# A change to a kernel

A Trainium2 kernel in Tile for eight cores. Each change is traced through the code before it is run; then its result is given, and at the end why.

## The inputs

From the reference program:

~~~python
D_MODEL = 1024
BATCH = 1
SEQ = 256
DEPTH = 1
CHUNK = 64
N_META = 16
D_MIX = D_MODEL
A_WIDTH = D_MIX // 2
A_HEAD_DIM = 64
A_HEADS = A_WIDTH // (2 * A_HEAD_DIM)
B_WIDTH = D_MIX - A_WIDTH
B_KEY_DIM = 128
B_VAL_DIM = 128
B_HEADS = B_WIDTH // B_VAL_DIM
ROPE_THETA = 10000.0
Q_BLOCK = 128
A_QK = A_HEADS * 2 * A_HEAD_DIM
A_V = A_HEADS * 2 * A_HEAD_DIM
B_QF = B_HEADS * B_KEY_DIM
B_IG = B_HEADS * B_VAL_DIM
IN_SPLITS = (A_QK, A_QK, A_V, B_QF, B_QF, B_IG, B_IG)
D_IN = A_QK * 2 + A_V + B_QF * 2 + B_IG * 2
N_EXPERTS = 32
TOP_K = 4
D_EXPERT = D_MODEL
SWIGLU_ALPHA = 1.702
SWIGLU_LIMIT = 7.0
EXPERT_BLOCK = 256
DEEPNORM_ALPHA = (2 * DEPTH) ** 0.25
DEEPNORM_BETA = (8 * DEPTH) ** -0.25
LN_EPS = 1e-5
RMS_EPS = 1e-5
kernel_name = 'hybrid_diffattn_hgrn2_moe_block'
_drawn_inputs = setup_float32
def setup_float32(seed: int = 0) -> dict:
    key = jax.random.key(0)
    ks = jax.random.split(key, 24)
    f32 = jnp.float32
    nrm = lambda k, s: jax.random.normal(k, s, f32)
    return {
        'x': nrm(ks[0], (BATCH, SEQ, D_MODEL)),
        'meta_tokens': nrm(ks[1], (N_META, D_MODEL)),
        'ln_emb_g': 1.0 + 0.02 * nrm(ks[2], (D_MODEL,)),
        'ln_emb_b': 0.02 * nrm(ks[3], (D_MODEL,)),
        'w_in': nrm(ks[4], (DEPTH, D_MODEL, D_IN)) * D_MODEL ** -0.5,
        'lambda_q1': 0.1 * nrm(ks[5], (DEPTH, A_HEAD_DIM)),
        'lambda_k1': 0.1 * nrm(ks[6], (DEPTH, A_HEAD_DIM)),
        'lambda_q2': 0.1 * nrm(ks[7], (DEPTH, A_HEAD_DIM)),
        'lambda_k2': 0.1 * nrm(ks[8], (DEPTH, A_HEAD_DIM)),
        'subln_g': 1.0 + 0.02 * nrm(ks[9], (DEPTH, 2 * A_HEAD_DIM)),
        'hgrn_lb_table': 0.5 * nrm(ks[10], (DEPTH + 1, B_QF)),
        'hgrn_norm_g': 1.0 + 0.02 * nrm(ks[11], (DEPTH, B_VAL_DIM)),
        'w_out': nrm(ks[12], (DEPTH, D_MIX, D_MODEL)) * (D_MIX ** -0.5) * DEEPNORM_BETA,
        'ln1_g': 1.0 + 0.02 * nrm(ks[13], (DEPTH, D_MODEL)),
        'ln1_b': 0.02 * nrm(ks[14], (DEPTH, D_MODEL)),
        'w_router': nrm(ks[15], (DEPTH, D_MODEL, N_EXPERTS)) * D_MODEL ** -0.5,
        'b_router': 0.01 * nrm(ks[16], (DEPTH, N_EXPERTS)),
        'w_gate_up': nrm(ks[17], (DEPTH, N_EXPERTS, D_MODEL, 2 * D_EXPERT)) * D_MODEL ** -0.5,
        'b_gate_up': 0.01 * nrm(ks[18], (DEPTH, N_EXPERTS, 2 * D_EXPERT)),
        'w_down': nrm(ks[19], (DEPTH, N_EXPERTS, D_EXPERT, D_MODEL)) * (D_EXPERT ** -0.5) * DEEPNORM_BETA,
        'b_down': 0.01 * nrm(ks[20], (DEPTH, N_EXPERTS, D_MODEL)),
        'ln2_g': 1.0 + 0.02 * nrm(ks[21], (DEPTH, D_MODEL)),
        'ln2_b': 0.02 * nrm(ks[22], (DEPTH, D_MODEL)),
    }
def setup_float32(seed=0):
    import zlib
    import numpy as np
    out = dict(_drawn_inputs(seed))
    spreads = {}
    factors = {'lambda_q1': 8.0,
     'subln_g': 3.368,
     'hgrn_lb_table': 2.848,
     'hgrn_norm_g': 4.573,
     'b_router': 3.047,
     'b_gate_up': 8.0,
     'b_down': 8.0,
     'ln2_g': 2.745,
     'ln2_b': 2.828}
    for name, (base, spread) in spreads.items():
        noise = np.random.default_rng([zlib.crc32(name.encode()), seed]).standard_normal(out[name].shape)
        drawn = base * np.exp(spread * noise) if base else spread * noise
        out[name] = jnp.asarray(drawn.astype(out[name].dtype))
    for name, factor in factors.items():
        out[name] = (out[name] * factor).astype(out[name].dtype)
    return out
def setup_inputs():
    return {k: jnp.asarray(v).astype(jnp.bfloat16) for k, v in setup_float32(0).items()}
~~~

## The kernel

This version passes the check below. Parts that the changes do not touch are left out, as marked.

~~~python
import numpy as np
import ml_dtypes
import concourse.bass as bass
import concourse.tile as tile
from concourse import mybir
# ... lines 6 to 15 stand in the diff
G8 = [list(range(8))]
ALL = ("core_a", "core_b", "hbm")
def input_shard_spec():
    return {
        "w_gate_up": (None, ALL, None, None),
        "b_gate_up": (None, ALL, None),
        "w_down": (None, ALL, None, None),
        "b_down": (None, ALL, None),
    }
def _consts():
    P = 128
    ident = np.eye(P, dtype=np.float32)
    rot = np.zeros((P, P), np.float32)
    for m in range(P):
        if m % 64 < 32:
            rot[m + 32, m] = -1.0
        else:
            rot[m - 32, m] = 1.0
    ut = np.triu(np.ones((P, P), np.float32), 1)
    ones = np.ones((P, P), np.float32)
    sel1 = np.zeros((P, 32), np.float32)
    for r in range(8):
        for p in range(16):
            sel1[r * 16 + p, (r % 2) * 16 + p] = 1.0
    sel2 = np.zeros((P, 2, 32), np.float32)
    for r in range(8):
        for p in range(16):
            for j in range(2):
                sel2[r * 16 + p, j, j * 16 + p] = 1.0
    lev = np.zeros((P, 8, P), np.float32)
    for i, m in enumerate((64, 32, 16, 8, 4, 2, 1)):
        for s in range(P):
            for t in range(P):
                if s // (2 * m) == t // (2 * m) and s % (2 * m) < m <= t % (2 * m):
                    lev[s, i, t] = 1.0
    lev[:, 7, :] = np.eye(P)
    iota = np.tile(np.arange(1, CAP + 1, dtype=np.float32)[None], (P, 1))
# ... lines 53 to 59 stand in the diff
        o += p.shape[1]
# ... lines 61 to 69 stand in the diff
        pos = np.concatenate([np.arange(16), oth, own, own]).astype(np.float32)
        ang = pos[None, :] * inv[:, None]
        ang = np.tile(ang, (4, 1))
        rope[j, :, 0] = np.cos(ang)
        rope[j, :, 1] = np.sin(ang)
# ... lines 75 to 104 stand in the diff
            return pool.tile(list(shape), dtype, name=name, tag=tag, bufs=bufs)
# ... lines 106 to 180 stand in the diff
            nc.scalar.activation(out=dst, in_=dst, func=AF.Exp, scale=-0.5)
        def ln_stats(src, p, name):
            st = sb([p, 2, 6], F32, name + "st")
            mv = sb([p, 2], F32, name + "mv")
            rs = sb([p, 1], F32, name + "rs")
            for i in range(2):
                nc.vector.bn_stats(out=st[:, i, :], in_=src[:, i * 512 : (i + 1) * 512])
# ... lines 188 to 237 stand in the diff
        nc.vector.tensor_scalar(out=lbe[:], in0=lbd[:], scalar1=43.0, scalar2=None, op0=A.min)
        nc.scalar.activation(out=lbe[:], in_=lbe[:], func=AF.Exp)
        lb1 = sb([128, 1], F32, "lb1")
        nc.vector.tensor_scalar(out=lb1[:], in0=lbe[:], scalar1=1.0, scalar2=None, op0=A.add)
        lb = sb([128, 1], F32, "lb")
        nc.vector.reciprocal(out=lb[:], in_=lb1[:])
# ... lines 244 to 266 stand in the diff
        nc.vector.tensor_mul(out=GS[:], in0=zq[:, 128:256], in1=SZ[:, 400:528])
        onesf = sb([128, 272], F32, "onesf")
        nc.gpsimd.memset(onesf[:], 1.0)
        B = sb([128, 272], F32, "B")
        nc.vector.tensor_tensor_scan(out=B[:], data0=onesf[:], data1=LF[:], initial=0.0, op0=A.mult, op1=A.add)
        DD = sb([128, 8, 128], F32, "DD")
        nc.gpsimd.memset(DD[:, 7, :], 0.0)
        Bo = B[:, OWN]
        for i, m in enumerate((64, 32, 16, 8, 4, 2, 1)):
            nb = 128 // (2 * m)
            b3 = Bo.rearrange("p (n w) -> p n w", w=2 * m)
            nc.vector.tensor_sub(
                out=DD[:, i, :].rearrange("p (n w) -> p n w", w=2 * m),
                in0=b3,
                in1=b3[:, :, m - 1 : m].to_broadcast([128, nb, 2 * m]),
            )
        nc.vector.scalar_tensor_tensor(out=DD[:, 0:7], in0=DD[:, 0:7], scalar=-1.0, in1=DD[:, 0:7], op0=A.mult, op1=A.min)
        EE = sb([128, 8, 128], BF, "EE")
        nc.scalar.activation(out=EE[:], in_=DD[:], func=AF.Exp)
        QE = sb([128, 8, 128], BF, "QE")
        KE = sb([128, 8, 128], BF, "KE")
        nc.vector.tensor_mul(out=QE[:], in0=EE[:], in1=QB[:].unsqueeze(1).to_broadcast([128, 8, 128]))
# ... lines 289 to 298 left out
        AS = sb([128, 8, 128], BF, "AS")
        for half in range(2):
            sp = ps()
            for i in range(4):
                l = half * 4 + i
                nc.tensor.matmul(sp[:, i * 128 : (i + 1) * 128], lhsT=KE[:, l, :], rhs=QE[:, l, :], start=True, stop=True)
            nc.vector.tensor_mul(
                out=AS[:, half * 4 : half * 4 + 4, :],
                in0=sp[:].rearrange("p (l t) -> p l t", l=4),
                in1=lev[:, half * 4 : half * 4 + 4, :],
            )
        sp = ps()
# ... lines 311 to 313 left out
        nc.scalar.copy(out=AP_[:, 0, :], in_=sp[:, 0:128])
        nc.scalar.copy(out=AP_[:16, 1, :], in_=sp[:16, 128:256])
        oB = ps()
        for l in range(8):
            nc.tensor.matmul(oB[:, 0:128], lhsT=AS[:, l, :], rhs=vi[:, 1, 1, :], start=(l == 0), stop=False)
        nc.tensor.matmul(oB[:, 0:128], lhsT=AP_[:, 0, :], rhs=vi[:, 0, 1, :], start=False, stop=False)
        nc.tensor.matmul(oB[:, 0:128], lhsT=AP_[:16, 1, :], rhs=vim[:, 1, :], start=False, stop=True)
        lp = sb([128, 2, 64], F32, "lp")
        nc.vector.tensor_mul(out=lp[:], in0=lamt[:, 0:4:2, :], in1=lamt[:, 1:4:2, :])
        ls = sb([128, 2], F32, "ls")
        nc.vector.reduce_sum(out=ls[:], in_=lp[:], axis=X)
        nc.scalar.activation(out=ls[:], in_=ls[:], func=AF.Exp)
# ... lines 326 to 331 stand in the diff
        nc.tensor.matmul(rp[:, 0:400], lhsT=rot, rhs=kqb[:], start=True, stop=True)
        r1 = sb([128, 400], F32, "r1")
        nc.vector.tensor_mul(out=r1[:], in0=kq[:, 0:400], in1=rope[:, 0, :])
        r2 = sb([128, 400], F32, "r2")
        nc.vector.tensor_mul(out=r2[:], in0=rp[:, 0:400], in1=rope[:, 1, :])
# ... lines 337 to 340 left out
        for m in range(2):
            sl = slice(m * 64, m * 64 + 64)
# ... lines 343 to 346 left out
        for m in range(2):
            s = ps()
            nc.tensor.matmul(s[:, 0:272], lhsT=qr[:, m, :], rhs=kr[:], start=True, stop=False)
            nc.tensor.matmul(s[:, 0:272], lhsT=mq, rhs=mk[:], start=False, stop=True)
            nc.vector.tensor_reduce(out=mx[:, m : m + 1], in_=s[:, 0:272], axis=X, op=A.max)
            nc.vector.tensor_scalar(out=mx[:, m : m + 1], in0=mx[:, m : m + 1], scalar1=-0.125, scalar2=None, op0=A.mult)
            nc.scalar.activation(out=ex[:, m, :], in_=s[:, 0:272], func=AF.Exp, scale=0.125, bias=mx[:, m : m + 1], accum_out=sm[:, m : m + 1])
# ... lines 354 to 370 left out
        nc.tensor.matmul(oA[:, 0:128], lhsT=aT[:16, 2, :], rhs=vim[:, 0, :], start=False, stop=True)
# ... lines 372 to 375 left out
        rsqrt(ss[:], ss[:], 1.0 / 128.0)
        yt = sb([128, 2, 128], BF, "yt")
        nc.vector.tensor_scalar(out=yt[:, 0, :], in0=oA[:, 0:128], scalar1=ss[:, 0:1], scalar2=None, op0=A.mult)
        nc.vector.scalar_tensor_tensor(out=yt[:, 1, :], in0=oB[:, 0:128], scalar=ss[:, 1:2], in1=GS[:], op0=A.mult, op1=A.mult)
        py = ps(BF, (128, 1024))
        for i in range(2):
            nc.tensor.transpose(py[:, i * 128 : (i + 1) * 128], yt[:, i, :], ident)
        yT = sb([128, 2, 128], BF, "yT")
        nc.vector.tensor_scalar(out=yT[:, 0, :], in0=py[:, 0:128], scalar1=vT[:, 16:17], scalar2=0.8, op0=A.mult, op1=A.mult)
        nc.vector.tensor_scalar(out=yT[:, 1, :], in0=py[:, 128:256], scalar1=vT[:, 17:18], scalar2=None, op0=A.mult)
        mixp = sb([128, D], BF, "mixp")
        for n in range(2):
            pm = ps()
            for i in range(2):
                nc.tensor.matmul(pm[:], lhsT=yT[:, i, :], rhs=wo[:, i, n * 512 : (n + 1) * 512], start=(i == 0), stop=(i == 1))
            if n == 0:
# ... lines 392 to 402 stand in the diff
            cc.wait_inc(cc.sems[0], inc, acquire=[mixr[:]])
        ep_cm.__exit__(None, None, None)
# ... lines 405 to 433 stand in the diff
        nc.vector.max(out=v8[:], in_=lg[:])
        nmx = sb([32, 1], F32, "nmx")
        nc.vector.tensor_scalar(out=nmx[:], in0=v8[:, 0:1], scalar1=-1.0, scalar2=None, op0=A.mult)
        eg = sb([32, 32], F32, "eg")
        nc.scalar.activation(out=eg[:], in_=lg[:], func=AF.Exp, bias=nmx[:])
        gt = sb([32, 32], F32, "gt")
        gs = sb([32, 1], F32, "gs")
        nc.vector.scalar_tensor_tensor(out=gt[:], in0=lg[:], scalar=v8[:, 3:4], in1=eg[:], op0=A.is_ge, op1=A.mult, accum_out=gs[:])
        nc.vector.reciprocal(out=gs[:], in_=gs[:])
        nc.vector.tensor_scalar(out=gt[:], in0=gt[:], scalar1=gs[:], scalar2=None, op0=A.mult)
        h1a = sb([128, 2, D], BF, "h1a")
        ga = sb([128, 2, 4], F32, "ga")
# ... lines 446 to 452 stand in the diff
                inc += cc.remote_dma_broadcast_einops(ga[:, j, :], gt[j * 16 : (j + 1) * 16, :], remote_sem=cc.sems[1], rearrange="R p (S e) -> S (R p) e")
            cc.wait_inc(cc.sems[1], inc, acquire=[ga[:]])
        sel = sb([128, 8], BF, "sel")
        gaf = ga[:].rearrange("p j e -> p (j e)")
        nc.vector.tensor_scalar(out=sel[:], in0=gaf, scalar1=0.0, scalar2=None, op0=A.is_gt)
        pp_ = ps()
        nc.tensor.matmul(pp_[:, 0:8], lhsT=ut, rhs=sel[:], start=True, stop=False)
        nc.tensor.matmul(pp_[:, 4:8], lhsT=ones, rhs=sel[:, 0:4], start=False, stop=True)
        pos = sb([128, 8], F32, "pos")
        nc.vector.scalar_tensor_tensor(out=pos[:], in0=pp_[:, 0:8], scalar=1.0, in1=sel[:], op0=A.add, op1=A.mult)
        Pm = sb([128, 8, CAP], BF, "Pm")
        nc.vector.tensor_tensor(
            out=Pm[:],
            in0=iota.unsqueeze(1).to_broadcast([128, 8, CAP]),
            in1=pos[:].unsqueeze(2).to_broadcast([128, 8, CAP]),
            op=A.is_equal,
        )
        Pg = sb([128, 8, CAP], BF, "Pg")
        nc.vector.tensor_mul(out=Pg[:], in0=Pm[:], in1=gaf.unsqueeze(2).to_broadcast([128, 8, CAP]))
        xeT = sb([128, 8, 4 * CAP], BF, "xeT")
        for k in range(8):
# ... lines 474 to 482 left out
            if k % 2 == 0:
                nc.scalar.copy(out=xeT[:, k, :], in_=px[:, 0 : 4 * CAP])
            else:
                nc.vector.tensor_copy(out=xeT[:, k, :], in_=px[:, 0 : 4 * CAP])
        PgT = sb([CAP, 2, 4, 128], BF, "PgT")
        pg = ps(BF, (128, 1024))
        for j in range(2):
            for e in range(4):
                nc.tensor.transpose(pg[:CAP, (j * 4 + e) * 128 : (j * 4 + e + 1) * 128], Pg[:, j * 4 + e, :], ident)
        nc.vector.tensor_copy(out=PgT[:].rearrange("p j q t -> p (j q t)"), in_=pg[:CAP, :])
        gab = sb([128, 8], BF, "gab")
        nc.vector.tensor_copy(out=gab[:], in_=gaf)
        pgt = ps(BF, (128, 1024))
        for j in range(2):
            nc.tensor.transpose(pgt[:4, j * 128 : (j + 1) * 128], gab[:, j * 4 : (j + 1) * 4], ident)
        gaT = sb([4, 2, 128], BF, "gaT")
        nc.vector.tensor_copy(out=gaT[:].rearrange("p j t -> p (j t)"), in_=pgt[:4, 0:256])
        pb = ps(BF, (128, 1024))
        nc.tensor.transpose(pb[:, 0:32], bgr[:, 0:256:2], ident[0:32, 0:32])
# ... lines 502 to 541 stand in the diff
                for f in range(8):
                    nc.tensor.matmul(py_[:CAP, :], lhsT=ac[:, f, :], rhs=wdn[e][:, f, n * 512 : (n + 1) * 512], start=(f == 0), stop=(f == 7))
                if n == 0:
                    nc.scalar.copy(out=y[:, 0:512], in_=py_[:CAP, :])
# ... lines 546 to 587 stand in the diff
        lp_cm.__exit__(None, None, None)
~~~

## The check

Each version is built for the chip and then run in the instruction-level simulator with its race detector on. The run must end, and the outputs must be finite and agree with the reference within bounds. A version can fail by a data race, a semaphore race, a deadlock, NaN or inf, wrong values, a read of memory that it has not written, or a refusal by the build. The simulator fills memory that was never written with NaN and refuses most reads of bytes that still belong to an earlier tile. Tile gives a tile its slot at its first write; tiles of one tag take their slots in the order in which the code first writes them, while other ready work may be reordered; a deadlock over slots is found when the kernel is built.

## Change 1, to the kernel above

~~~diff
--- before.py
+++ after.py
@@ -6,10 +6,11 @@
 F32 = mybir.dt.float32
 BF = mybir.dt.bfloat16
 A = mybir.AluOpType
+SYNC = mybir.DependencyInfo(mybir.DependencyClass.Sync, mybir.DependencyReason.DATA)
 AF = mybir.ActivationFunctionType
 X = mybir.AxisListType.X
 D = 1024
-CAP = 96
+CAP = 128
 NW = 6
 ALPHA = 2.0 ** 0.25
 EPS = 1e-5
@@ -53,7 +54,9 @@
     mq = np.zeros((P, P), np.float32)
     mq[0, :] = 1.0
     mq[1, :64] = 1.0
-    parts = [ident, rot, ut, ones, sel1, sel2.reshape(P, 64), iota, mq, lev.reshape(P, 1024)]
+    b4 = 0.25 * (np.arange(P)[:, None] % 32 == np.arange(P)[None, :] % 32)
+    q4 = 1.0 * (np.arange(P)[:, None] == np.arange(P)[None, :] // 32)
+    parts = [ident, rot, ut, ones, sel1, sel2.reshape(P, 64), iota, mq, b4, q4, lev.reshape(P, 1024)]
     offs, o = [], 0
     for p in parts:
         offs.append(o)
@@ -61,9 +64,9 @@
     return np.concatenate(parts, axis=1).astype(ml_dtypes.bfloat16), offs
 def _dyn_consts():
     inv = 1.0 / (10000.0 ** (np.arange(0, 64, 2, dtype=np.float32) / 64.0))
-    rope = np.zeros((2, 128, 2, 400), np.float32)
-    km = np.zeros((2, 2, 272), np.float32)
-    flag = np.zeros((2, 128, 1), np.float32)
+    tab = np.zeros((2, 128, 1074), np.float32)
+    rope = tab[:, :, 0:800].reshape(2, 128, 2, 400)
+    km = tab[:, :, 800:1072]
     for j in range(2):
         own = 16 + j * 128 + np.arange(128)
         oth = 16 + (1 - j) * 128 + np.arange(128)
@@ -75,30 +78,30 @@
         if j == 0:
             km[j, 0, 16:144] = -30000.0
         km[j, 1, 144 + 64:] = -30000.0
-        flag[j] = float(j)
-    return rope.astype(ml_dtypes.bfloat16), km.astype(ml_dtypes.bfloat16), flag
+        tab[j, :, 0:800] = rope[j].reshape(128, 800)
+        tab[j, :, 1072:] = 43.0 if j else -100.0
+    return tab.astype(ml_dtypes.bfloat16)
 def kernel(tc: tile.TileContext, ins: dict, outs: list) -> None:
     nc = tc.nc
     out = outs[0]
     spid = nc.sync.partition_id()
     hh = nc.sync.snap(spid // 2)
     jj = nc.sync.snap(spid % 2)
+    gpid = nc.gpsimd.partition_id()
     cnp, co = _consts()
-    ropenp, kmnp, flagnp = _dyn_consts()
+    dnp = _dyn_consts()
     c_d = nc.inline_tensor(cnp, name="cst")
-    rope_d = nc.inline_tensor(ropenp, name="ropet")
-    km_d = nc.inline_tensor(kmnp, name="kmt")
-    flag_d = nc.inline_tensor(flagnp, name="flagt")
+    dyn_d = nc.inline_tensor(dnp, name="dynt")
     with tc.sbuf_pool(name="cp", bufs=1) as cp, tc.sbuf_pool(name="wp", bufs=1) as wp, tc.psum_pool(name="pp", bufs=1) as pp:
         ep_cm = tc.sbuf_pool(name="ep", bufs=1)
         ep = ep_cm.__enter__()
         cur = [ep]
         def ps(dtype=F32, shape=(128, 512)):
             return pp.tile(list(shape), dtype, name="ps", tag="ps", bufs=8)
-        PERSIST = {"epsb", "cst", "gb", "hr", "h1", "mixr", "h1a", "ga", "fr", "oa", "vec", "vT", "flag", "wr", "br", "bgr", "bdn", "idf", "wrf"}
-        TAGS = {"xt": ("a", 2), "xn": ("a", 2), "DD": ("a", 2)}
-        for nm in ("xm", "xnm", "NZ", "EZ", "CZ", "SZ", "EE", "QE", "KE", "AS"):
-            TAGS[nm] = ("b", 5)
+        PERSIST = {"epsb", "cst", "gln", "hr", "h1", "mixr", "h1a", "ga", "fr", "oa", "vT", "wr", "br", "bgr", "bdn", "b4f", "wrf", "idf", "ah1"}
+        TAGS = {"xnm": ("c", 1), "DD": ("c", 1), "xm": ("d", 1), "EE": ("d", 1)}
+        for nm in ("NZ", "EZ", "CZ", "SZ", "QE", "KE", "AS"):
+            TAGS[nm] = ("b", 4)
         def sb(shape, dtype, name):
             tag, bufs = TAGS.get(name, (name, 1))
             pool = cp if name in PERSIST else cur[0]
@@ -106,75 +109,81 @@
         x = ins["x"][0]
         xt = sb([128, 2, D], BF, "xt")
         xm = sb([16, D], BF, "xm")
+        cst = sb([128, cnp.shape[1]], BF, "cst")
+        vec = sb([16, 128], BF, "vec")
+        vec2 = sb([4, 128], BF, "vec2")
+        wi = sb([128, 8, 7, 128], BF, "wi")
+        dyn = sb([128, 1074], BF, "dyn")
+        wo = sb([128, 2, D], BF, "wo")
+        nc.scalar.dma_start(out=xm[:], in_=ins["meta_tokens"][:, :])
+        nc.scalar.dma_start(out=vec[0:8, :], in_=ins["ln_emb_g"][:].rearrange("(a b) -> a b", b=128))
+        nc.scalar.dma_start(out=vec[8:16, :], in_=ins["ln_emb_b"][:].rearrange("(a b) -> a b", b=128))
+        nc.scalar.dma_start(out=cst[:, 0:256], in_=c_d[:, 0:256])
         nc.sync.dma_start(out=xt[:, 1, :], in_=x[bass.ds(jj * 128, 128), :])
         nc.sync.dma_start(out=xt[:, 0, :], in_=x[bass.ds((1 - jj) * 128, 128), :])
-        nc.scalar.dma_start(out=xm[:], in_=ins["meta_tokens"][:, :])
-        cst = sb([128, cnp.shape[1]], BF, "cst")
-        nc.scalar.dma_start(out=cst[:], in_=c_d[:, :])
-        wi = sb([128, 8, 7, 128], BF, "wi")
         w_in = ins["w_in"][0].rearrange("(k p) (g c) -> p k g c", p=128, c=512)
         for k in range(8):
             nc.sync.dma_start(out=wi[:, k], in_=w_in[:, k, :, bass.ds(hh * 128, 128)])
-        vec = sb([22, 128], BF, "vec")
-        nc.scalar.dma_start(out=vec[0:8, :], in_=ins["ln_emb_g"][:].rearrange("(a b) -> a b", b=128))
-        nc.scalar.dma_start(out=vec[8:16, :], in_=ins["ln_emb_b"][:].rearrange("(a b) -> a b", b=128))
-        nc.scalar.dma_start(out=vec[16:17, :], in_=ins["subln_g"][:, :])
-        nc.scalar.dma_start(out=vec[17:18, :], in_=ins["hgrn_norm_g"][:, :])
-        nc.sync.dma_start(out=vec[18:20, :], in_=ins["hgrn_lb_table"][:, bass.ds(hh * 128, 128)])
-        flag = sb([128, 1], F32, "flag")
-        nc.sync.dma_start(out=flag[:], in_=flag_d[jj, :, :])
-        rope = sb([128, 2, 400], BF, "rope")
-        nc.sync.dma_start(out=rope[:], in_=rope_d[jj, :, :, :])
-        mk = sb([128, 272], BF, "mk")
-        nc.gpsimd.memset(mk[:], 0.0)
-        nc.sync.dma_start(out=mk[0:2, :], in_=km_d[jj, :, :])
+            if k == 3:
+                nc.sync.dma_start(out=vec2[2:4, :], in_=ins["hgrn_lb_table"][:, bass.ds(hh * 128, 128)])
+                nc.sync.dma_start(out=dyn[:], in_=dyn_d[jj, :, :])
+        nc.gpsimd.dma_start(out=vec2[0:1, :], in_=ins["subln_g"][:, :])
+        nc.gpsimd.dma_start(out=vec2[1:2, :], in_=ins["hgrn_norm_g"][:, :])
         lamt = sb([128, 4, 64], BF, "lamt")
         for i, nm in enumerate(("lambda_q1", "lambda_k1", "lambda_q2", "lambda_k2")):
-            nc.scalar.dma_start(out=lamt[:, i, :], in_=ins[nm][0].partition_broadcast(128))
-        wo = sb([128, 2, D], BF, "wo")
+            nc.gpsimd.dma_start(out=lamt[:, i, :], in_=ins[nm][0].partition_broadcast(128))
+        nc.gpsimd.dma_start(out=cst[:, 256:], in_=c_d[:, 256:])
         nc.sync.dma_start(out=wo[:, 0, :], in_=ins["w_out"][0, bass.ds(hh * 128, 128), :])
         nc.sync.dma_start(out=wo[:, 1, :], in_=ins["w_out"][0, bass.ds(hh * 128 + 512, 128), :])
-        xr = sb([32, D], BF, "xr")
-        nc.sync.dma_start(out=xr[0:16, :], in_=x[bass.ds(spid * 16, 16), :])
-        nc.sync.dma_start(out=xr[16:32, :], in_=x[bass.ds(spid * 16 + 128, 16), :])
-        gb = sb([32, 4, D], BF, "gb")
-        ge = sb([32, 2, D], BF, "ge")
-        for i, nm in enumerate(("ln_emb_g", "ln_emb_b")):
-            nc.scalar.dma_start(out=ge[:, i, :], in_=ins[nm][:].partition_broadcast(32))
-        for i, nm in enumerate(("ln1_g", "ln1_b", "ln2_g", "ln2_b")):
-            nc.scalar.dma_start(out=gb[:, i, :], in_=ins[nm][0].partition_broadcast(32))
+        xr = sb([128, 256], BF, "xr")
+        for j in range(2):
+            for q in range(4):
+                nc.gpsimd.dma_start(out=xr[q * 32 + j * 16 : q * 32 + j * 16 + 16, :], in_=x[bass.ds(gpid * 16 + j * 128, 16), q * 256 : (q + 1) * 256])
+        gq = sb([4, 6, 256], BF, "gq")
+        for i, nm in enumerate(("ln_emb_g", "ln_emb_b", "ln1_g", "ln1_b", "ln2_g", "ln2_b")):
+            v = ins[nm][:] if i < 2 else ins[nm][0]
+            nc.gpsimd.dma_start(out=gq[:, i, :], in_=v.rearrange("(q f) -> q f", q=4))
         wr = sb([128, 8, 32], BF, "wr")
-        nc.scalar.dma_start(out=wr[:], in_=ins["w_router"][0].rearrange("(k p) e -> p k e", p=128))
+        nc.gpsimd.dma_start(out=wr[:], in_=ins["w_router"][0].rearrange("(k p) e -> p k e", p=128))
         br = sb([32, 32], BF, "br")
-        nc.scalar.dma_start(out=br[:], in_=ins["b_router"][0].partition_broadcast(32))
+        nc.gpsimd.dma_start(out=br[:], in_=ins["b_router"][0].partition_broadcast(32))
         bgr = sb([32, 256], BF, "bgr")
-        nc.scalar.dma_start(out=bgr[:], in_=ins["b_gate_up"][0].rearrange("e (m c) -> (e m) c", c=256))
+        nc.gpsimd.dma_start(out=bgr[:], in_=ins["b_gate_up"][0].rearrange("e (m c) -> (e m) c", c=256))
         bdn = sb([4, D], BF, "bdn")
-        nc.scalar.dma_start(out=bdn[:], in_=ins["b_down"][0])
+        nc.gpsimd.dma_start(out=bdn[:], in_=ins["b_down"][0])
         wgu, wdn = [], []
         wg_src, wd_src = ins["w_gate_up"][0], ins["w_down"][0]
+        wq = []
+        def wload(dst, src):
+            d = nc.sync.dma_start(out=dst, in_=src)
+            if len(wq) >= 3:
+                tc.add_manual_dep(d.ins, wq[-3].ins.name, SYNC, reason="bound the queue ahead of the exchanges")
+            wq.append(d)
         for e in range(4):
             halves = []
             src = wg_src[e].rearrange("(k p) c -> p k c", p=128)
             for hf in range(2):
                 t = wp.tile([128, 4, 2048], BF, name="w", tag="w", bufs=NW)
-                for k in range(0, 4, 2):
-                    nc.sync.dma_start(out=t[:, k : k + 2], in_=src[:, hf * 4 + k : hf * 4 + k + 2])
+                for k in range(4):
+                    wload(t[:, k], src[:, hf * 4 + k])
                 halves.append(t)
             wgu.append(halves)
             t = wp.tile([128, 8, 1024], BF, name="w", tag="w", bufs=NW)
             src = wd_src[e].rearrange("(k p) c -> p k c", p=128)
-            for k in range(0, 8, 4):
-                nc.sync.dma_start(out=t[:, k : k + 4], in_=src[:, k : k + 4])
+            for k in range(0, 8, 2):
+                wload(t[:, k : k + 2], src[:, k : k + 2])
             wdn.append(t)
         def c(i, n):
             return cst[:, co[i] : co[i] + n]
         ident, rot, ut, ones = c(0, 128), c(1, 128), c(2, 128), c(3, 128)
-        sel1, iota, mq = c(4, 32), c(6, CAP), c(7, 128)
+        sel1, iota, mq, b4, q4 = c(4, 32), c(6, CAP), c(7, 128), c(8, 128), c(9, 128)
         sel2 = c(5, 64).rearrange("p (j m) -> p j m", j=2)
-        lev = c(8, 1024).rearrange("p (l t) -> p l t", l=8)
+        rope = dyn[:, 0:800].rearrange("p (a b) -> p a b", a=2)
+        mk = dyn[:, 800:1072]
+        lev = c(10, 1024).rearrange("p (l t) -> p l t", l=8)
         epsb = sb([128, 1], F32, "epsb")
-        nc.gpsimd.memset(epsb[:], EPS)
+        nc.vector.memset(epsb[:], EPS)
+        nc.scalar.preload_act_table_set("natural_log_exp_and_others")
         def rsqrt(dst, src, scale):
             p = src.shape[0]
             nc.scalar.activation(out=dst, in_=src, func=AF.Ln, scale=scale, bias=epsb[:p, :])
@@ -188,50 +197,62 @@
             nc.vector.bn_aggr(out=mv[:], in_=st[:].rearrange("p a b -> p (a b)"))
             rsqrt(rs[:], mv[:, 1:2], 1.0)
             return mv[:, 0:1], rs[:]
+        def ln_quarters(src, name):
+            st = sb([128, 6], F32, name + "st")
+            mv = sb([128, 2], F32, name + "mv")
+            m2 = sb([128, 2], F32, name + "m2")
+            rs = sb([128, 1], F32, name + "rs")
+            nc.vector.bn_stats(out=st[:], in_=src)
+            nc.vector.bn_aggr(out=mv[:], in_=st[:])
+            nc.vector.scalar_tensor_tensor(out=mv[:, 1:2], in0=mv[:, 0:1], scalar=mv[:, 0:1], in1=mv[:, 1:2], op0=A.mult, op1=A.add)
+            pst = ps()
+            nc.tensor.matmul(pst[:, 0:2], lhsT=b4f[:], rhs=mv[:], start=True, stop=True)
+            nc.vector.tensor_copy(out=m2[:], in_=pst[:, 0:2])
+            nc.vector.scalar_tensor_tensor(out=rs[:], in0=m2[:, 0:1], scalar=m2[:, 0:1], in1=m2[:, 1:2], op0=A.mult, op1=A.subtract)
+            rsqrt(rs[:], rs[:], -1.0)
+            return m2[:, 0:1], rs[:]
         pv = ps(BF, (128, 1024))
-        nc.tensor.transpose(pv[:, 0:20], vec[0:20, :], ident[0:20, 0:20])
+        nc.tensor.transpose(pv[:, 0:16], vec[0:16, :], ident[0:16, 0:16])
         vT = sb([128, 20], F32, "vT")
-        nc.vector.tensor_copy(out=vT[:], in_=pv[:, 0:20])
-        xn = sb([128, 2, D], BF, "xn")
-        xnm = sb([16, D], BF, "xnm")
-        for i in (1, 0):
-            mu, rs = ln_stats(xt[:, i, :], 128, f"x{i}")
-            nc.vector.tensor_scalar(out=xn[:, i, :], in0=xt[:, i, :], scalar1=mu, scalar2=rs, op0=A.subtract, op1=A.mult)
-        mu, rs = ln_stats(xm[:], 16, "xm")
-        nc.vector.tensor_scalar(out=xnm[:], in0=xm[:], scalar1=mu, scalar2=rs, op0=A.subtract, op1=A.mult)
+        nc.vector.tensor_copy(out=vT[:, 0:16], in_=pv[:, 0:16])
+        idf = sb([128, 128], F32, "idf")
+        nc.vector.tensor_copy(out=idf[:], in_=ident)
+        xn = sb([128, 2, D], F32, "xn")
+        xnm = sb([16, D], F32, "xnm")
+        for i in (1, 0, 2):
+            src = xm[:] if i == 2 else xt[:, i, :]
+            dst = xnm[:] if i == 2 else xn[:, i, :]
+            mu, rs = ln_stats(src, src.shape[0], f"x{i}")
+            nc.vector.tensor_scalar(out=dst, in0=src, scalar1=mu, scalar2=rs, op0=A.subtract, op1=A.mult)
         hT = sb([128, 8, 272], BF, "hT")
         for k in range(8):
-            pt = ps(BF, (128, 1024))
-            nc.tensor.transpose(pt[:, 144:272], xn[:, 1, k * 128 : (k + 1) * 128], ident)
-            nc.tensor.transpose(pt[:, 16:144], xn[:, 0, k * 128 : (k + 1) * 128], ident)
-            nc.tensor.transpose(pt[:, 0:16], xnm[:, k * 128 : (k + 1) * 128], ident[0:16, 0:16])
+            pt = ps()
+            nc.tensor.transpose(pt[:, 144:272], xn[:, 1, k * 128 : (k + 1) * 128], idf[:])
+            nc.tensor.transpose(pt[:, 16:144], xn[:, 0, k * 128 : (k + 1) * 128], idf[:])
+            nc.tensor.transpose(pt[:, 0:16], xnm[:, k * 128 : (k + 1) * 128], idf[0:16, 0:16])
             if k % 2 == 0:
                 nc.scalar.activation(out=hT[:, k, :], in_=pt[:, 0:272], func=AF.Identity, scale=vT[:, k : k + 1], bias=vT[:, 8 + k : 9 + k])
             else:
                 nc.vector.tensor_scalar(out=hT[:, k, :], in0=pt[:, 0:272], scalar1=vT[:, k : k + 1], scalar2=vT[:, 8 + k : 9 + k], op0=A.mult, op1=A.add)
         OWN = slice(144, 272)
-        zf = ps()
-        for k in range(8):
-            nc.tensor.matmul(zf[:, 0:272], lhsT=wi[:, k, 4, :], rhs=hT[:, k, :], start=(k == 0), stop=(k == 7))
-        zq = ps()
-        for k in range(8):
-            nc.tensor.matmul(zq[:, 0:128], lhsT=wi[:, k, 3, :], rhs=hT[:, k, OWN], start=(k == 0), stop=(k == 7))
-        for k in range(8):
-            nc.tensor.matmul(zq[:, 128:256], lhsT=hT[:, k, OWN], rhs=wi[:, k, 6, :], start=(k == 0), stop=(k == 7))
-        kq = ps()
-        for k in range(8):
-            nc.tensor.matmul(kq[:, 0:272], lhsT=wi[:, k, 1, :], rhs=hT[:, k, :], start=(k == 0), stop=(k == 7))
-        for k in range(8):
-            nc.tensor.matmul(kq[:, 272:400], lhsT=wi[:, k, 0, :], rhs=hT[:, k, OWN], start=(k == 0), stop=(k == 7))
+        zf, zq, kq = ps(), ps(), ps()
+        pvis = [ps() for _ in range(3)]
+        segs = ((16, 128), (144, 128), (0, 16))
         vi = sb([128, 2, 2, 128], BF, "vi")
         vim = sb([16, 2, 128], BF, "vim")
-        for i, (lo, n) in enumerate(((16, 128), (144, 128), (0, 16))):
-            pvi = ps()
-            pview = pvi[:n, 0:256].rearrange("p (g c) -> p g c", g=2)
-            for k in range(8):
-                nc.tensor.matmul(pview, lhsT=hT[:, k, lo : lo + n], rhs=wi[:, k, 2:6:3, :], start=(k == 0), stop=(k == 7))
-            dst = vim[:] if i == 2 else vi[:, i]
-            nc.scalar.copy(out=dst, in_=pview)
+        for k in range(8):
+            st_, sp_ = (k == 0), (k == 7)
+            nc.tensor.matmul(zf[:, 0:272], lhsT=wi[:, k, 4, :], rhs=hT[:, k, :], start=st_, stop=sp_)
+            nc.tensor.matmul(zq[:, 0:128], lhsT=wi[:, k, 3, :], rhs=hT[:, k, OWN], start=st_, stop=False)
+            nc.tensor.matmul(zq[:, 128:256], lhsT=hT[:, k, OWN], rhs=wi[:, k, 6, :], start=False, stop=sp_)
+            nc.tensor.matmul(kq[:, 0:272], lhsT=wi[:, k, 1, :], rhs=hT[:, k, :], start=st_, stop=False)
+            nc.tensor.matmul(kq[:, 272:400], lhsT=wi[:, k, 0, :], rhs=hT[:, k, OWN], start=False, stop=sp_)
+            for i, (lo, n) in enumerate(segs):
+                pview = pvis[i][:n, 0:256].rearrange("p (g c) -> p g c", g=2)
+                nc.tensor.matmul(pview, lhsT=hT[:, k, lo : lo + n], rhs=wi[:, k, 2:6:3, :], start=st_, stop=sp_)
+        pv2 = ps(BF, (128, 1024))
+        nc.tensor.transpose(pv2[:, 0:4], vec2[:], ident[0:4, 0:4])
+        nc.vector.tensor_copy(out=vT[:, 16:20], in_=pv2[:, 0:4])
         lbd = sb([128, 1], F32, "lbd")
         nc.vector.tensor_sub(out=lbd[:], in0=vT[:, 19:20], in1=vT[:, 18:19])
         lbe = sb([128, 1], F32, "lbe")
@@ -244,23 +265,27 @@
         omlb = sb([128, 1], F32, "omlb")
         nc.vector.tensor_mul(out=omlb[:], in0=lbe[:], in1=lb[:])
         nc.vector.tensor_scalar(out=omlb[:], in0=omlb[:], scalar1=128.0 ** -0.5, scalar2=None, op0=A.mult)
+        capo = sb([128, 1], F32, "capo")
+        nc.vector.tensor_copy(out=capo[:], in_=dyn[:, 1072:1073])
         NZ = sb([128, 528], F32, "NZ")
         nc.vector.tensor_scalar(out=NZ[:, 0:272], in0=zf[:, 0:272], scalar1=-1.0, scalar2=43.0, op0=A.mult, op1=A.min)
+        nc.vector.tensor_scalar(out=NZ[:, 16:144], in0=NZ[:, 16:144], scalar1=capo[:], scalar2=None, op0=A.min)
         nc.vector.tensor_scalar(out=NZ[:, 272:528], in0=zq[:, 0:256], scalar1=-1.0, scalar2=43.0, op0=A.mult, op1=A.min)
         EZ = sb([128, 528], F32, "EZ")
-        nc.scalar.activation(out=EZ[:], in_=NZ[:], func=AF.Exp)
         CZ = sb([128, 528], F32, "CZ")
-        nc.scalar.activation(out=CZ[:], in_=EZ[:], func=AF.Ln, bias=1.0)
         SZ = sb([128, 528], F32, "SZ")
+        AZ = sb([128, 272], F32, "AZ")
+        FS, GQ = slice(0, 272), slice(272, 528)
+        nc.scalar.activation(out=EZ[:, FS], in_=NZ[:, FS], func=AF.Exp)
+        nc.scalar.activation(out=AZ[:], in_=EZ[:, FS], func=AF.Ln, scale=lb[:], bias=1.0)
+        nc.scalar.activation(out=CZ[:, FS], in_=EZ[:, FS], func=AF.Ln, bias=1.0)
+        LF = sb([128, 272], F32, "LF")
+        nc.vector.tensor_sub(out=LF[:], in0=AZ[:], in1=CZ[:, FS])
+        nc.scalar.activation(out=EZ[:, GQ], in_=NZ[:, GQ], func=AF.Exp)
+        nc.scalar.activation(out=CZ[:, GQ], in_=EZ[:, GQ], func=AF.Ln, bias=1.0)
         nc.scalar.activation(out=SZ[:], in_=CZ[:], func=AF.Exp, scale=-1.0)
-        AZ = sb([128, 272], F32, "AZ")
-        nc.scalar.activation(out=AZ[:], in_=EZ[:, 0:272], func=AF.Ln, scale=lb[:], bias=1.0)
-        LF = sb([128, 272], F32, "LF")
-        nc.vector.tensor_sub(out=LF[:], in0=AZ[:], in1=CZ[:, 0:272])
-        nc.vector.tensor_scalar(out=LF[:, 16:144], in0=LF[:, 16:144], scalar1=flag[:], scalar2=None, op0=A.mult)
         KB = sb([128, 272], BF, "KB")
         nc.vector.tensor_mul(out=KB[:], in0=EZ[:, 0:272], in1=SZ[:, 0:272])
-        nc.vector.tensor_scalar(out=KB[:, 16:144], in0=KB[:, 16:144], scalar1=flag[:], scalar2=None, op0=A.mult)
         QB = sb([128, 128], BF, "QB")
         nc.vector.scalar_tensor_tensor(out=QB[:], in0=zq[:, 0:128], scalar=omlb[:], in1=SZ[:, 272:400], op0=A.mult, op1=A.mult)
         GS = sb([128, 128], F32, "GS")
@@ -326,6 +351,10 @@
         nlam = sb([128, 1], F32, "nlam")
         nc.vector.tensor_sub(out=nlam[:], in0=ls[:, 1:2], in1=ls[:, 0:1])
         nc.vector.tensor_scalar(out=nlam[:], in0=nlam[:], scalar1=-0.2, scalar2=None, op0=A.add)
+        for i in range(3):
+            n = segs[i][1]
+            pview = pvis[i][:n, 0:256].rearrange("p (g c) -> p g c", g=2)
+            nc.scalar.copy(out=vim[:] if i == 2 else vi[:, i], in_=pview)
         kqb = sb([128, 400], BF, "kqb")
         nc.scalar.copy(out=kqb[:], in_=kq[:, 0:400])
         rp = ps()
@@ -392,11 +421,19 @@
                 nc.scalar.copy(out=mixp[:, 0:512], in_=pm[:])
             else:
                 nc.vector.tensor_copy(out=mixp[:, 512:1024], in_=pm[:])
-        hr = sb([32, D], F32, "hr")
-        mu, rs = ln_stats(xr[:], 32, "xr")
-        nc.vector.scalar_tensor_tensor(out=hr[:], in0=xr[:], scalar=mu, in1=ge[:, 0, :], op0=A.subtract, op1=A.mult)
-        nc.vector.scalar_tensor_tensor(out=hr[:], in0=hr[:], scalar=rs, in1=ge[:, 1, :], op0=A.mult, op1=A.add)
-        nc.vector.tensor_scalar(out=hr[:], in0=hr[:], scalar1=ALPHA, scalar2=None, op0=A.mult)
+        b4f = sb([128, 128], F32, "b4f")
+        nc.gpsimd.tensor_copy(out=b4f[:], in_=b4)
+        wrf = sb([128, 8, 32], F32, "wrf")
+        nc.gpsimd.tensor_copy(out=wrf[:], in_=wr[:])
+        gln = sb([128, 6, 256], F32, "gln")
+        for i in range(3):
+            pgl = ps()
+            nc.tensor.matmul(pgl[:], lhsT=q4[0:4, :], rhs=gq[:, 2 * i : 2 * i + 2, :], start=True, stop=True)
+            nc.scalar.activation(out=gln[:, 2 * i : 2 * i + 2, :].rearrange("p a b -> p (a b)"), in_=pgl[:], func=AF.Identity, scale=ALPHA if i == 0 else 1.0)
+        hr = sb([128, 256], F32, "hr")
+        mu, rs = ln_quarters(xr[:], "xr")
+        nc.vector.scalar_tensor_tensor(out=hr[:], in0=xr[:], scalar=mu, in1=gln[:, 0, :], op0=A.subtract, op1=A.mult)
+        nc.vector.scalar_tensor_tensor(out=hr[:], in0=hr[:], scalar=rs, in1=gln[:, 1, :], op0=A.mult, op1=A.add)
         mixr = sb([128, D], BF, "mixr")
         with tc.collective(replica_groups=G8, shared_outs=[mixr[:]], sems=1) as cc:
             inc = cc.remote_dma_broadcast_einops(mixr[:], mixp[:], remote_sem=cc.sems[0], rearrange="R (S p) f -> S (R p) f")
@@ -405,29 +442,25 @@
         lp_cm = tc.sbuf_pool(name="lp", bufs=1, reuse_waits="tile")
         lpool = lp_cm.__enter__()
         cur[0] = lpool
-        x1 = sb([32, D], F32, "x1")
-        for n in range(2):
-            pm = ps()
-            nc.tensor.matmul(pm[:32, :], lhsT=sel1, rhs=mixr[:, n * 512 : (n + 1) * 512], start=True, stop=True)
-            nc.vector.tensor_add(out=x1[:, n * 512 : (n + 1) * 512], in0=pm[:32, :], in1=hr[:, n * 512 : (n + 1) * 512])
-        mu, rs = ln_stats(x1[:], 32, "x1")
-        h1 = sb([32, D], F32, "h1")
-        nc.vector.scalar_tensor_tensor(out=h1[:], in0=x1[:], scalar=mu, in1=gb[:, 0, :], op0=A.subtract, op1=A.mult)
-        nc.vector.scalar_tensor_tensor(out=h1[:], in0=h1[:], scalar=rs, in1=gb[:, 1, :], op0=A.mult, op1=A.add)
-        h1b = sb([32, D], BF, "h1b")
-        nc.vector.tensor_copy(out=h1b[:], in_=h1[:])
-        idf = sb([32, 32], F32, "idf")
-        nc.vector.tensor_copy(out=idf[:], in_=ident[0:32, 0:32])
-        wrf = sb([128, 8, 32], F32, "wrf")
-        nc.vector.tensor_copy(out=wrf[:], in_=wr[:])
+        x1 = sb([128, 256], F32, "x1")
+        pm = ps()
+        for q in range(4):
+            nc.tensor.matmul(pm[q * 32 : (q + 1) * 32, 0:256], lhsT=sel1, rhs=mixr[:, q * 256 : (q + 1) * 256], start=True, stop=True)
+        nc.vector.tensor_add(out=x1[:], in0=pm[:, 0:256], in1=hr[:])
+        mu, rs = ln_quarters(x1[:], "x1")
+        h1 = sb([128, 256], F32, "h1")
+        h1b = sb([128, 256], BF, "h1b")
+        nc.vector.scalar_tensor_tensor(out=h1[:], in0=x1[:], scalar=mu, in1=gln[:, 2, :], op0=A.subtract, op1=A.mult)
+        nc.vector.scalar_tensor_tensor(out=h1[:], in0=h1[:], scalar=rs, in1=gln[:, 3, :], op0=A.mult, op1=A.add)
+        nc.scalar.copy(out=h1b[:], in_=h1[:])
         pt = ps()
-        for k in range(8):
-            nc.tensor.transpose(pt[:, k * 32 : (k + 1) * 32], h1[:, k * 128 : (k + 1) * 128], idf[:])
-        h1T = sb([128, 8, 32], F32, "h1T")
-        nc.vector.tensor_copy(out=h1T[:], in_=pt[:, 0:256].rearrange("p (k t) -> p k t", k=8))
+        for k in range(2):
+            nc.tensor.transpose(pt[:, k * 128 : (k + 1) * 128], h1[:, k * 128 : (k + 1) * 128], idf[:])
+        h1T = sb([128, 2, 4, 32], F32, "h1T")
+        nc.vector.tensor_copy(out=h1T[:].rearrange("p k q t -> p (k q t)"), in_=pt[:, 0:256])
         pl = ps()
         for k in range(8):
-            nc.tensor.matmul(pl[:32, 0:32], lhsT=h1T[:, k, :], rhs=wrf[:, k, :], start=(k == 0), stop=(k == 7))
+            nc.tensor.matmul(pl[:32, 0:32], lhsT=h1T[:, k % 2, k // 2, :], rhs=wrf[:, k, :], start=(k == 0), stop=(k == 7))
         lg = sb([32, 32], F32, "lg")
         nc.vector.tensor_add(out=lg[:], in0=pl[:32, 0:32], in1=br[:])
         v8 = sb([32, 8], F32, "v8")
@@ -446,7 +479,9 @@
         with tc.collective(replica_groups=G8, shared_outs=[h1a[:], ga[:]], sems=2) as cc:
             inc = 0
             for j in range(2):
-                inc += cc.remote_dma_broadcast_einops(h1a[:, j, :], h1b[j * 16 : (j + 1) * 16, :], remote_sem=cc.sems[0], repeat="R p f -> S (R p) f")
+                for q in range(4):
+                    r0 = q * 32 + j * 16
+                    inc += cc.remote_dma_broadcast_einops(h1a[:, j, q * 256 : (q + 1) * 256], h1b[r0 : r0 + 16, :], remote_sem=cc.sems[0], repeat="R p f -> S (R p) f")
             cc.wait_inc(cc.sems[0], inc, acquire=[h1a[:]])
             inc = 0
             for j in range(2):
@@ -502,40 +537,64 @@
         nc.tensor.transpose(pb[:, 32:64], bgr[:, 1:256:2], ident[0:32, 0:32])
         bgT = sb([128, 2, 4, 8], F32, "bgT")
         nc.vector.tensor_copy(out=bgT[:].rearrange("p u e m -> p (u e m)"), in_=pb[:, 0:64])
+        ah1 = sb([128, 256], F32, "ah1")
+        nc.gpsimd.tensor_scalar(out=ah1[:], in0=h1[:], scalar1=ALPHA, scalar2=None, op0=A.mult)
         ysb = []
-        HC = 4 * CAP
+        def gu_mm(pgu, e, mh, k):
+            for u in range(2):
+                for mm in range(4):
+                    m = mh * 4 + mm
+                    nc.tensor.matmul(
+                        pgu[u][:, mm * CAP : (mm + 1) * CAP],
+                        lhsT=wgu[e][k // 4][:, k % 4, m * 256 + u : (m + 1) * 256 : 2],
+                        rhs=xeT[:, k, e * CAP : (e + 1) * CAP],
+                        start=(k == 0 and mm == 0),
+                        stop=(k == 7 and mm == 3),
+                    )
+        def gu_act(pgu, e, mh, ac):
+            gs_ = []
+            for u in range(2):
+                t = lpool.tile([128, 4, CAP], F32, name="gu", tag=f"gu{u}", bufs=2)
+                nc.vector.tensor_tensor(
+                    out=t[:],
+                    in0=pgu[u][:].rearrange("p (m s) -> p m s", m=4),
+                    in1=bgT[:, u, e, mh * 4 : mh * 4 + 4].unsqueeze(2).to_broadcast([128, 4, CAP]),
+                    op=A.add,
+                )
+                gs_.append(t)
+            tg, tu = gs_
+            nc.vector.tensor_scalar(out=tg[:], in0=tg[:], scalar1=7.0, scalar2=None, op0=A.min)
+            nc.vector.tensor_scalar(out=tu[:], in0=tu[:], scalar1=-7.0, scalar2=7.0, op0=A.max, op1=A.min)
+            sg = lpool.tile([128, 4, CAP], F32, name="sg", tag="sg", bufs=2)
+            nc.scalar.activation(out=sg[:], in_=tg[:], func=AF.Sigmoid, scale=1.702)
+            nc.vector.tensor_mul(out=tg[:], in0=tg[:], in1=sg[:])
+            nc.vector.scalar_tensor_tensor(out=ac[:, mh * 4 : mh * 4 + 4, :], in0=tu[:], scalar=1.0, in1=tg[:], op0=A.add, op1=A.mult)
+        fp = sb([128, 2, D], BF, "fp")
+        pfs = None
         for e in range(4):
             ac = lpool.tile([128, 8, CAP], BF, name="ac", tag="ac", bufs=2)
-            for mh in range(2):
-                pgu = [ps(), ps()]
-                for mm in range(4):
-                    m = mh * 4 + mm
-                    for u in range(2):
-                        for k in range(8):
-                            nc.tensor.matmul(
-                                pgu[u][:, mm * CAP : (mm + 1) * CAP],
-                                lhsT=wgu[e][k // 4][:, k % 4, m * 256 + u : (m + 1) * 256 : 2],
-                                rhs=xeT[:, k, e * CAP : (e + 1) * CAP],
-                                start=(k == 0),
-                                stop=(k == 7),
-                            )
-                gs_ = []
-                for u in range(2):
-                    t = lpool.tile([128, 4, CAP], F32, name="gu", tag=f"gu{u}", bufs=2)
-                    nc.vector.tensor_tensor(
-                        out=t[:],
-                        in0=pgu[u][:, 0:HC].rearrange("p (m s) -> p m s", m=4),
-                        in1=bgT[:, u, e, mh * 4 : mh * 4 + 4].unsqueeze(2).to_broadcast([128, 4, CAP]),
-                        op=A.add,
-                    )
-                    gs_.append(t)
-                tg, tu = gs_
-                nc.vector.tensor_scalar(out=tg[:], in0=tg[:], scalar1=7.0, scalar2=None, op0=A.min)
-                nc.vector.tensor_scalar(out=tu[:], in0=tu[:], scalar1=-7.0, scalar2=7.0, op0=A.max, op1=A.min)
-                sg = lpool.tile([128, 4, CAP], F32, name="sg", tag="sg", bufs=2)
-                nc.scalar.activation(out=sg[:], in_=tg[:], func=AF.Sigmoid, scale=1.702)
-                nc.vector.tensor_mul(out=tg[:], in0=tg[:], in1=sg[:])
-                nc.vector.scalar_tensor_tensor(out=ac[:, mh * 4 : mh * 4 + 4, :], in0=tu[:], scalar=1.0, in1=tg[:], op0=A.add, op1=A.mult)
+            if e < 3:
+                pg4 = [[ps(), ps()] for _ in range(2)]
+                for kh in range(2):
+                    for mh in range(2):
+                        for k in range(kh * 4, kh * 4 + 4):
+                            gu_mm(pg4[mh], e, mh, k)
+                for mh in range(2):
+                    gu_act(pg4[mh], e, mh, ac)
+            else:
+                pfs = [[ps(), ps()] for _ in range(2)]
+                for j in range(2):
+                    for n in range(2):
+                        ns = slice(n * 512, (n + 1) * 512)
+                        nc.tensor.matmul(pfs[j][n][:], lhsT=gaT[:, j, :], rhs=bdn[:, ns], start=True, stop=False)
+                        for q in range(3):
+                            nc.tensor.matmul(pfs[j][n][:], lhsT=PgT[:, j, q, :], rhs=ysb[q][:, ns], start=False, stop=False)
+                for mh in range(2):
+                    pgu = [ps(), ps()]
+                    for k in range(8):
+                        gu_mm(pgu, e, mh, k)
+                    gu_act(pgu, e, mh, ac)
+                nc.scalar.preload_act_table_set("natural_log_exp_and_others")
             y = lpool.tile([CAP, D], BF, name="y", tag="y", bufs=4)
             for n in range(2):
                 py_ = ps()
@@ -546,42 +605,39 @@
                 else:
                     nc.vector.tensor_copy(out=y[:, 512:1024], in_=py_[:CAP, :])
             ysb.append(y)
-        fp = sb([128, 2, D], BF, "fp")
-        for j in range(2):
-            for n in range(2):
-                pf = ps()
-                ns = slice(n * 512, (n + 1) * 512)
-                nc.tensor.matmul(pf[:], lhsT=gaT[:, j, :], rhs=bdn[:, ns], start=True, stop=False)
-                for q in range(4):
-                    nc.tensor.matmul(pf[:], lhsT=PgT[:, j, q, :], rhs=ysb[q][:, ns], start=False, stop=(q == 3))
-                if n == 0:
-                    nc.scalar.copy(out=fp[:, j, ns], in_=pf[:])
+        for n in range(2):
+            ns = slice(n * 512, (n + 1) * 512)
+            for j in range(2):
+                nc.tensor.matmul(pfs[j][n][:], lhsT=PgT[:, j, 3, :], rhs=ysb[3][:, ns], start=False, stop=True)
+                if j == 0:
+                    nc.scalar.copy(out=fp[:, j, ns], in_=pfs[j][n][:])
                 else:
-                    nc.vector.tensor_copy(out=fp[:, j, ns], in_=pf[:])
+                    nc.vector.tensor_copy(out=fp[:, j, ns], in_=pfs[j][n][:])
         fr = sb([128, 2, D], BF, "fr")
         with tc.collective(replica_groups=G8, shared_outs=[fr[:]], sems=1) as cc:
             inc = 0
+            for n in range(2):
+                ns = slice(n * 512, (n + 1) * 512)
+                for j in range(2):
+                    inc += cc.remote_dma_broadcast_einops(fr[:, j, ns], fp[:, j, ns], remote_sem=cc.sems[0], rearrange="R (S p) f -> S (R p) f")
+            cc.wait_inc(cc.sems[0], inc, acquire=[fr[:]])
+        x2 = sb([128, 256], F32, "x2")
+        pf = ps()
+        for q in range(4):
             for j in range(2):
-                inc += cc.remote_dma_broadcast_einops(fr[:, j, :], fp[:, j, :], remote_sem=cc.sems[0], rearrange="R (S p) f -> S (R p) f")
-            cc.wait_inc(cc.sems[0], inc, acquire=[fr[:]])
-        ah1 = sb([32, D], F32, "ah1")
-        nc.vector.tensor_scalar(out=ah1[:], in0=h1[:], scalar1=ALPHA, scalar2=None, op0=A.mult)
-        x2 = sb([32, D], F32, "x2")
-        for n in range(2):
-            ns = slice(n * 512, (n + 1) * 512)
-            pf = ps()
-            for j in range(2):
-                nc.tensor.matmul(pf[:32, :], lhsT=sel2[:, j, :], rhs=fr[:, j, ns], start=(j == 0), stop=(j == 1))
-            nc.vector.tensor_add(out=x2[:, ns], in0=pf[:32, :], in1=ah1[:, ns])
-        mu, rs = ln_stats(x2[:], 32, "x2")
-        o2 = sb([32, D], BF, "o2")
-        nc.vector.scalar_tensor_tensor(out=x2[:], in0=x2[:], scalar=mu, in1=gb[:, 2, :], op0=A.subtract, op1=A.mult)
-        nc.vector.scalar_tensor_tensor(out=o2[:], in0=x2[:], scalar=rs, in1=gb[:, 3, :], op0=A.mult, op1=A.add)
+                nc.tensor.matmul(pf[q * 32 : (q + 1) * 32, 0:256], lhsT=sel2[:, j, :], rhs=fr[:, j, q * 256 : (q + 1) * 256], start=(j == 0), stop=(j == 1))
+        nc.vector.tensor_add(out=x2[:], in0=pf[:, 0:256], in1=ah1[:])
+        mu, rs = ln_quarters(x2[:], "x2")
+        o2 = sb([128, 256], BF, "o2")
+        nc.vector.scalar_tensor_tensor(out=x2[:], in0=x2[:], scalar=mu, in1=gln[:, 4, :], op0=A.subtract, op1=A.mult)
+        nc.vector.scalar_tensor_tensor(out=o2[:], in0=x2[:], scalar=rs, in1=gln[:, 5, :], op0=A.mult, op1=A.add)
         oa = sb([128, 2, D], BF, "oa")
         with tc.collective(replica_groups=G8, shared_outs=[oa[:]], sems=1) as cc:
             inc = 0
             for j in range(2):
-                inc += cc.remote_dma_broadcast_einops(oa[:, j, :], o2[j * 16 : (j + 1) * 16, :], remote_sem=cc.sems[0], repeat="R p f -> S (R p) f")
+                for q in range(4):
+                    r0 = q * 32 + j * 16
+                    inc += cc.remote_dma_broadcast_einops(oa[:, j, q * 256 : (q + 1) * 256], o2[r0 : r0 + 16, :], remote_sem=cc.sems[0], repeat="R p f -> S (R p) f")
             cc.wait_inc(cc.sems[0], inc, acquire=[oa[:]])
         for j in range(2):
             nc.sync.dma_start(out=out[0, j * 128 : (j + 1) * 128, :], in_=oa[:, j, :])
~~~

### Trace

1. The diff in order.
 - CAP goes to 128; SYNC is added; `b4` and `q4` join cst, with `lev` at index 10.
 - rope, km and flag merge into one `dyn` table [128,1074].
 - TAGS and PERSIST change: c holds xnm, DD; d holds xm, EE; b has 4 slots; xn becomes F32.
 - Loads move between queues; `vec` splits into `vec` and `vec2`; xr becomes [128,256]; weight DMAs get manual dependencies.
 - `ln_quarters` is added; transposes go through `idf`.
 - Projections loop with k outermost into six banks `zf, zq, kq, pvis[0..2]`; the vi/vim copies are removed there.
 - The flag multiplies become a cap on NZ.
 - After `nlam`, copies from `pvis` into vi/vim are added.
 - gln, hr, x1, h1, h1T, x2, o2 take the quarter layout.
 - The expert loop becomes k-outer; `pfs` is opened at e=3; the collectives are cut into quarters.

2. Constants. cst has 512+32+64+128+128+128+128+1024 = 2144 columns, and c(8), c(9), c(10) match the list order. `tab[:, :, 0:800].reshape` on a strided slice gives a copy, but `tab[j, :, 0:800] = rope[j].reshape(128, 800)` writes it back. `km` is a plain slice, so `km[j, 0, ...]` and `km[j, 1, ...]` fill rows 0 and 1 and the other rows stay 0, as the old memset left them. Closed.

3. Does the cap replace the flag? At j=0, NZ[:, 16:144] becomes at most -100, so EZ is about 4e-44 or 0, CZ and AZ are 0, LF is 0 and KB is about 0. At j=1 the cap 43 changes nothing. -100 and 43 are exact in bf16. Equivalent.

4. vT. `pv` gives columns 0:16 and `pv2` columns 16:20 from `vec2`: subln, hgrn norm, then the two lb rows. The readers vT[:,16:17], 17:18, 18:19 and 19:20 agree, and the lbd subtraction follows the pv2 copy.

5. Shared banks in the projections. For zq at k=0, `start=st_` on columns 0:128 clears the bank's bits and sets only those columns; columns 128:256 with start=False find clear bits and overwrite. At k=4 and k=7 both add. kq is the same with 0:272 and 272:400. The Trainium skill's PSUM page gives this idiom: `first_mm` only on the first matmul in the bank, with disjoint columns. Right sums.

6. Who now writes vi and vim, and before which reads? The old projection loop ended with `nc.scalar.copy(out=dst, in_=pview)`; the diff deletes it. The only new writer is `nc.scalar.copy(out=vim[:] if i == 2 else vi[:, i], in_=pview)`, placed after `nc.vector.tensor_scalar(out=nlam[:], ... scalar1=-0.2`.

7. The readers in unchanged text: `nc.tensor.matmul(oB[:, 0:128], lhsT=AS[:, l, :], rhs=vi[:, 1, 1, :], ...)` for l=0..7, then `rhs=vi[:, 0, 1, :]`, then `rhs=vim[:, 1, :]`. They stand directly before `lp = sb(...)`, `ls`, `nlam`. The traced order is thus: projections, AS, AP_, oB matmuls reading vi and vim, lp, ls, nlam, then the copies.

8. Could scheduling put the copies first? Tile takes dependencies from the order in which the code issues accesses. A read traced before any write has no producer; the later copy becomes a write after a read and is ordered behind the oB matmuls. So reordering makes nothing better. On the first trip l=0, vi[:,1,1,:] is an `ep` tile with no earlier write and, since a slot comes at the first write, no slot yet. The same holds at l=7 and for vim.

9. Could another line write them? The printed text and the diff show no other write of vi or vim. Lines 289-298 and 311-313 are left out and untouched by the diff; nothing printed suggests a writer there. The fault stands on the printed lines. The read of `vim[:, 0, :]` for oA comes after the copies and is fine.

10. Tag rotation. Group b writes NZ, EZ, CZ, SZ, QE, KE, AS into 4 slots: NZ is done after the two EZ activations, CZ after SZ and LF, EZ after KB, SZ after GS, all free of QE, KE and AS. xnm is released by the transposes before DD; xm before EE. No cycle.

11. Quarter layout. xr row q*32+j*16+p holds feature quarter q. `pm[q * 32 : ...]` starts at 0, 32, 64, 96, legal column tiles, each clearing its own quadrant. h1T[:, k%2, k//2, :] with feature q*256+kk*128 matches router chunk 2q+kk. In `ln_quarters`, rs = mean² − E[x²], and Ln with scale -1.0 restores the variance; `b4` averages the four rows of equal p%32. Consistent.

12. Experts. `start=(k == 0 and mm == 0)` clears the full bank once, and mm=1..3 overwrite clear bits; 4·128 fills the 512 columns. At e=3, pfs hold 4 banks and pgu/py_ share 4, with pgu freed by gu_act before py_ needs a slot from the free pool. pfs read ysb[0..2] there and ysb[3] later. Sound.

13. Weight DMAs. Each waits for the third before it, always earlier in order, so this adds no backward edge. Space: cp shrinks by about 6 KB (gb, hr, h1) and ep grows by about 6 KB (xn, the tags, gq, less ge and xr); net growth is a few hundred bytes, so the sum is skipped.

14. Forecast. One fault is certain on every schedule: the oB matmuls read vi and vim before the only copies that fill them. It is met as a read of unwritten memory, possibly already when the read finds a tile without a slot; NaN in oB would be only its consequence. All other places closed.

Verdict before the run: it reads memory that it has not written, or goes out of bounds (chance of passing: 3 in 100).

### Result

The version read memory that it had not written, or went out of bounds.

~~~text
concourse.bass_interp.WorkerFailure: Worker process crashed during simulation: 1 (exit code 1), 2 (exit code 1), 3 (exit code 1), 4 (exit code 1), 5 (exit code 1), 6 (exit code 1), 7 (exit code 1), 8 (exit code 1)
Worker 1 raised RuntimeError: Attempt to read data for sbuf tensor vi_313 (id: 48) accessed memory that's uninitialized
(The other workers' errors are in this exception's `raised`, and on stderr.)
~~~

## Trying a fix

Steps 6 to 8 of the trace found this fault. The message's `vi_313` is the tile `vi`, which the `oB` matmuls read before its only printed writer, the copy from `pvis` after `nlam`. Tensor id 48 and the worker numbers add nothing. The copies must stand before `oB = ps()`, for `vim` too.

~~~diff
--- before.py
+++ after.py
@@ -339,4 +339,8 @@
         nc.scalar.copy(out=AP_[:, 0, :], in_=sp[:, 0:128])
         nc.scalar.copy(out=AP_[:16, 1, :], in_=sp[:16, 128:256])
+        for i in range(3):
+            n = segs[i][1]
+            pview = pvis[i][:n, 0:256].rearrange("p (g c) -> p g c", g=2)
+            nc.scalar.copy(out=vim[:] if i == 2 else vi[:, i], in_=pview)
         oB = ps()
         for l in range(8):
@@ -352,8 +356,4 @@
         nc.vector.tensor_sub(out=nlam[:], in0=ls[:, 1:2], in1=ls[:, 0:1])
         nc.vector.tensor_scalar(out=nlam[:], in0=nlam[:], scalar1=-0.2, scalar2=None, op0=A.add)
-        for i in range(3):
-            n = segs[i][1]
-            pview = pvis[i][:n, 0:256].rearrange("p (g c) -> p g c", g=2)
-            nc.scalar.copy(out=vim[:] if i == 2 else vi[:, i], in_=pview)
         kqb = sb([128, 400], BF, "kqb")
         nc.scalar.copy(out=kqb[:], in_=kq[:, 0:400])
~~~

The three copies fill both blocks of `vi` and all 16 rows of `vim` before the ten `oB` matmuls, which now depend on them. No tile is added, and the three `pvis` banks are released before `oB` takes one, so pressure on the eight banks falls. The k-outer projections stay. The remaining risk is a second fault hidden behind the early stop, in the quarter layout, the expert loop or the collectives; the printed lines show none. Chance of passing: 87 in 100.

The patched version passed the check.

The run confirms the order for both `vi` and `vim`, and nothing printed fails after it; it was not run on a chip. The patch cures the fault and gives up only the copies' place after `nlam`. Directly after the projection loop would also do. The forecast's "released before `oB` takes one" is too strong: the first `oB` matmul reads only `vi[:, 1, 1, :]`, so the other two banks may still be held.

## Why change 1 failed

Dependencies follow the order in which the code issues accesses, so the writing line must precede the reading line; the code's order and the message together give this rule. Before the change, the copy inside the projection loop protected the `oB` matmuls.

A chip would be harmed: `oB` would be summed from whatever bytes lie in the tile, and `oB` feeds `yt`, hence the output. Not run on a chip.

The trace in hindsight. Steps 6 to 8 decided it: the deleted copy, the `oB` readers, and the order that no scheduling turns round.

Step 14 allowed that the failure might come "possibly already when the read finds a tile without a slot". The message settles that doubt: the build went through and the simulator refused the read as one of unwritten bytes, so the "no slot yet" of step 8 is not what stopped the version.

Step 9 rested partly on left-out lines 289-298 and 311-313; the message confirms that nothing there had filled the bytes of `vi` that were read, and says nothing of `vim`.

Step 12's 4·128 = 512 columns holds, and step 10's tag order agrees with the code. Step 2 is false where it says that the `reshape` of `tab[:, :, 0:800]` gives a copy: splitting the contiguous last axis gives a view, so the write-back is redundant and the table is right either way. Step 1 is too broad in "the collectives are cut into quarters": the sends into `h1a` and `oa` are, while those into `fr` are cut into halves and those into `mixr` and `ga` are unchanged.

The trace named no second fault, and the patched version passed without another repair.

To carry over. When a line that fills a tile is moved later in a Tile kernel, find every line that reads what it writes, in the unchanged text too, and check that the new place still precedes the first of them.
